# A change to a kernel

A Trainium2 kernel in Tile. Each change is traced through the code before it is run; then its result is given, and at the end why.

## The inputs

From the reference program:

~~~python
D_MODEL = 1024
BATCH = 1
SEQ = 256
DEPTH = 2
HEAD_DIM = 64
ATT_HEADS = D_MODEL // 128
ATT_WIDTH = ATT_HEADS * HEAD_DIM
DILATED_CONFIGS = ((128, 1), (512, 4), (2048, 16))
BLOCK = 128
ROPE_THETA = 10000.0
RWKV_HEAD = 64
RWKV_HEADS = D_MODEL // 128
RWKV_WIDTH = RWKV_HEADS * RWKV_HEAD
DECAY_LORA = 64
AAA_LORA = 64
GATE_LORA = 128
RWKV_COLS = 3 * RWKV_WIDTH + DECAY_LORA + AAA_LORA + GATE_LORA
GMLP_CHUNK = 128
GMLP_GROUPS = 8
GMLP_WIDTH = D_MODEL // 2
GMLP_GROUP_DIM = GMLP_WIDTH // GMLP_GROUPS
N_BRANCH = 3
IN_COLS = 3 * ATT_WIDTH + RWKV_COLS + 2 * GMLP_WIDTH + N_BRANCH * D_MODEL
D_FF = 2816
CONV_WIDTH = 3
RMS_EPS = 1e-6
LN_EPS = 1e-5
GN_EPS = 64e-5
N_HEADS = 8
KV_HEADS = 2
GROUP = N_HEADS // KV_HEADS
Q_DIM = N_HEADS * HEAD_DIM
KV_DIM = KV_HEADS * HEAD_DIM
WINDOW = 128
NUM_BUCKETS = 32
MAX_DISTANCE = 128
CONV_DIM = 512
CONV_WIDTH_2 = 31
N_BRANCHES = 2
GATE_DIM = N_BRANCHES * D_MODEL
PLE_DIM = 256
NEG_INF = -1e9
def setup_inputs(seed=0):
    out = dict(first_inputs(seed))
    for name, value in second_inputs(seed + 1).items():
        if name != "x":
            out[name + "_2"] = value
    return out
def setup_inputs(seed=0):
    import zlib
    import numpy as np
    out = dict(_drawn_inputs(seed))
    spreads = {}
    factors = {'norm_mix': 3.244,
     'rwkv_w_up': 8.0,
     'rwkv_a0': 8.0,
     'rwkv_k_k': 6.893,
     'rwkv_k_a': 5.451,
     'rwkv_gn_w': 8.0,
     'rwkv_gn_b': 8.0,
     'gmlp_ln_g': 8.0,
     'gmlp_ln_b': 8.0,
     'gmlp_b_s': 6.561,
     'ffn_conv_b': 8.0,
     'rel_bias_2': 8.0,
     'norm_ffn1_2': 5.476,
     'norm_mix_2': 6.201,
     'q_norm_2': 8.0,
     'k_norm_2': 8.0,
     'sink_2': 8.0,
     'conv_b_2': 12.279,
     'conv_ln_g_2': 20.535,
     'conv_ln_b_2': 20.197,
     'norm_ffn2_2': 6.141,
     'norm_pe_2': 64.0}
    for name, (base, spread) in spreads.items():
        noise = np.random.default_rng([zlib.crc32(name.encode()), seed]).standard_normal(out[name].shape)
        drawn = base * np.exp(spread * noise) if base else spread * noise
        out[name] = __import__('jax').numpy.asarray(drawn.astype(out[name].dtype))
    for name, factor in factors.items():
        out[name] = (out[name] * factor).astype(out[name].dtype)
    return out
~~~

## The kernel

This version passes the check below. Parts that the changes do not touch are left out, as marked.

~~~python
from contextlib import ExitStack
import math
import numpy as np
import concourse.bass as bass
import concourse.tile as tile
from concourse import mybir
F32 = mybir.dt.float32
F32R = mybir.dt.float32r
AF = mybir.ActivationFunctionType
ALU = mybir.AluOpType
AX = mybir.AxisListType
PSUM = bass.MemoryType.PSUM
DRAM = bass.MemoryType.DRAM
MUL, ADD, SUB, MAX = ALU.mult, ALU.add, ALU.subtract, ALU.max
S = 256
D = 1024
NF = 22
DEPTH = 2
NT = 511
C1 = -0.5 * math.exp(-0.5)
ADA_EVERY = 0.67
ADA_BUFS = 2
PTAPS = 7
ADA_PE = 2
FILL = {("f", 0): ((0, 0), (0, 1)), ("f", 1): ((1, 0), (1, 1))}
PBANKS = (4, 2, 2)
PACE = (0.8, 1.5)
VA = {}
VB = {}
def _cols(table, spec):
    at = 0
    for name, n in spec:
        table[name] = at
        at += n
    return at
NVA = _cols(VA, [("norm_mix", 8), ("norm_ffn", 8), ("mu", 14), ("w0", 4), ("a0", 4), ("k_k", 4), ("k_a", 4),
                 ("r_k", 4), ("gn_w", 4), ("gn_b", 4), ("cw0", 22), ("cw1", 22), ("cw2", 22), ("cb", 22), ("ada", 48), ("ln_g", 4), ("ln_b", 4)])
NVB = _cols(VB, [("norm_ffn1", 8), ("norm_mix", 8), ("norm_ffn2", 8), ("norm_pe", 8), ("qn", 4), ("kn", 1),
                 ("cw", 124), ("cb", 4), ("lg", 4), ("lb", 4)])
CA = {}
NCA = _cols(CA, [("ident", 128), ("blk", 128), ("blk2", 2), ("smask", 128), ("lev", 384), ("eye", 64), ("scan", 256),
                 ("cos", 256), ("sin", 256), ("lnc", 384), ("causal", 128)])
class K:
    def __init__(self, tc, ctx, ins):
        self.tc, self.nc, self.ins = tc, tc.nc, ins
        E = ctx.enter_context
        self.const = E(tc.tile_pool(name="const", bufs=1))
        self.xp = E(tc.tile_pool(name="xp", bufs=1))
        self.hp = E(tc.tile_pool(name="hp", bufs=17))
        self.wk = E(tc.tile_pool(name="wk", bufs=5))
        self.pm = E(tc.tile_pool(name="pm", bufs=PBANKS[0], space=PSUM))
        self.pa = E(tc.tile_pool(name="pa", bufs=PBANKS[1], space=PSUM))
        self.pr = E(tc.tile_pool(name="pr", bufs=PBANKS[2], space=PSUM))
        self.dr = E(tc.tile_pool(name="dr", bufs=1, space=DRAM))
# ... lines 55 to 63 left out
        self.ones = self.const.tile([128, 128], F32, name="ones")
        nc.vector.memset(self.ones, 1.0 / D)
        self.cols = {}
        self.ca = self.const.tile([128, NCA], F32, name="ca")
    def load_ident(self):
        self.nc.scalar.dma_start(self.ca[:, :128], self.ins["ca"][:, :128])
    def load_consts(self):
        m = CA["cos"]
        self.nc.sync.dma_start(self.ca[:, 128:m], self.ins["ca"][:, 128:m])
        self.nc.sync.dma_start(self.ca[:, m:], self.ins["ca"][:, m:])
    def c(self, name, n):
        return self.ca[:, CA[name]:CA[name] + n]
    def k(self, value):
        if value not in self.cols:
            t = self.const.tile([128, 1], F32, name=f"k{len(self.cols)}")
            self.nc.vector.memset(t, value)
            self.cols[value] = t
        return self.cols[value]
    def nm(self, p="t"):
        self.n += 1
        return f"{p}{self.n}"
    def load_x(self):
        t = self.xp.tile([128, 8, S], F32, name="x")
        for i, e in enumerate((self.nc.sync, self.nc.scalar)):
            self.tc.keep_in_program_order(e.dma_start(t[:, 4 * i:4 * i + 4, :], self.ins["x"][:, 4 * i:4 * i + 4, :]))
        return [t[:, k, :] for k in range(8)]
    def tmp(self, n=512):
        if n <= S:
            return self.wk.tile([128, S], F32, tag="t1", name=self.nm("t"), bufs=8)[:, :n]
        return self.wk.tile([128, 512], F32, tag="t2", name=self.nm("t"), bufs=4)[:, :n]
    def h1(self):
        return self.hp.tile([128, S], F32, tag="h", name=self.nm("h"))
    def ps(self):
        return self.pm.tile([128, 512], F32, tag="mm", name=self.nm("ps"))
    def rec(self):
        return self.pr.tile([128, 512], F32, tag="rec", name=self.nm("rec"))
    def aux(self):
        return self.pa.tile([128, 512], F32, tag="aux", name=self.nm("aux"))
    def ring(self, kind):
        pools = [(p, n) for p, nr, ns in self.wps for n in [nr if kind == "raw" else ns] if n]
        order = [(p, n) for r in range(max(n for _, n in pools)) for p, n in pools if r < n]
        i = self.turn[kind]
        self.turn[kind] += 1
        return order[i % len(order)]
    def wload(self, src, n):
        nc = self.nc
        step = 1024 if n % 1024 == 0 else 768
        parts = []
        for a in range(0, n, step):
            m = min(n - a, step)
            p, b = self.ring("raw")
            raw = p.tile([128, 1024], F32, tag="raw", bufs=b, name=self.nm("raw"))
            nc.sync.dma_start(raw[:, :m], src[:, a:a + m])
            p, b = self.ring("split")
            hi = p.tile([128, 1024], F32R, tag="hi", bufs=b, name=self.nm("hi"))
            lo = p.tile([128, 1024], F32R, tag="lo", bufs=b, name=self.nm("lo"))
# ... lines 120 to 123 left out
        def get(c, w=128):
            i, o = c // step, c % step
            return parts[i][0][:, o:o + w], parts[i][1][:, o:o + w]
        return get
    def run(self, products):
        for i, (out, a, b, kw) in enumerate(products):
            ins = self.nc.tensor.matmul(out, a, b, **kw)
            if i:
                self.tc.keep_in_program_order(ins)
    def tick(self, step=ADA_EVERY):
        self.due += step
        while self.due >= 1:
            self.due -= 1
            if self.bg:
                self.bg.pop(0)[1]()
    def need(self, key):
        while self.bg and self.bg[0][0] <= key:
            self.bg.pop(0)[1]()
        self.ada_flush()
    def ada_flush(self, keep=0):
        while len(self.ada_pend) > keep:
            self.ada_pend.pop(0)()
    def weights(self, pool, raw, split):
        self.wps.append((pool, raw, split))
    def mm3(self, ps, w, x, first, last):
        mm = self.nc.tensor.matmul
        mm(ps, w[0], x[0], start=first, stop=False)
        mm(ps, w[0], x[1], start=False, stop=False)
        mm(ps, w[1], x[0], start=False, stop=last)
    def fpair(self, w, x, kt, cols, ps=None):
        ps = self.ps() if ps is None else ps
        for i, c in enumerate(cols):
            for k in range(kt):
                self.mm3(ps[:, i * S:(i + 1) * S], w(c + k * 128), x[k], k == 0, k == kt - 1)
        return ps
    def fmulti(self, ws, x, kt, cols):
        ps = [[self.ps()[:, :S], self.aux()[:, :S]] for _ in ws]
        for k in range(kt):
            for w, p in zip(ws, ps):
                for i, c in enumerate(cols):
                    self.mm3(p[i], w(c + k * 128), x[k], k == 0, k == kt - 1)
        return ps
    def tpair(self, w, x, tt):
        ps = self.ps()
        mm = self.nc.tensor.matmul
        sl = slice(tt * 128, tt * 128 + 128)
        for k in range(8):
            h, l = w(k * 256, 256)
            mm(ps[:, :256], x[k][0][:, sl], h, start=k == 0, stop=False)
            mm(ps[:, :256], x[k][1][:, sl], h, start=False, stop=False)
            mm(ps[:, :256], x[k][0][:, sl], l, start=False, stop=k == 7)
        return ps
    def split(self, src, scale=None, pool=None, tag="h", **kw):
        nc = self.nc
        pool = pool or self.hp
        h = pool.tile([128, S], F32R, tag=tag, name=self.nm("h"), **kw)
        l = pool.tile([128, S], F32R, tag=tag, name=self.nm("l"), **kw)
        if scale is None:
            nc.scalar.copy(h, src)
            nc.vector.tensor_tensor(l, src, h, SUB)
        else:
            nc.scalar.activation(h, src, AF.Copy, scale=scale)
            nc.vector.scalar_tensor_tensor(l, src, scale, h, MUL, SUB)
        return h, l
    def mean_sq(self, x, scale=None, tail=False):
        nc = self.nc
        acc, last = None, None
        for k in range(8):
            sq = self.tmp(S)
            if scale is None:
                nc.scalar.square(sq, x[k])
            else:
                nc.scalar.activation(sq, x[k], AF.Square, scale=scale[:, k:k + 1])
            if k == 7 and tail:
                last = sq
                break
            if acc is not None:
                nc.vector.tensor_tensor(sq, acc, sq, ADD)
            acc = sq
        ps = self.aux()
        parts = [acc] if last is None else [acc, last]
        for t in range(2):
            for i, a in enumerate(parts):
                nc.tensor.matmul(ps[:, t:t + 1], a[:, t * 128:t * 128 + 128], self.ones[:, 0:1], start=i == 0, stop=i == len(parts) - 1)
        return ps[:, :2]
    def rms(self, x, spread=True, tail=False, both=False):
        r = self.inv_rms(self.mean_sq(x, None, tail))
        b = self.spread(r, spread)
        return (r, b) if both else b
    def inv_rms(self, ms):
        nc = self.nc
        r = self.wk.tile([128, 4], F32, tag="st", name=self.nm("rc"), bufs=4)[:, :2]
        nc.scalar.activation(r, ms, AF.Sqrt, bias=self.k(1e-6))
        nc.vector.reciprocal(r, r)
        return r
    def spread(self, r, copy=True):
        nc = self.nc
        ps = self.aux()
        for t in range(2):
            nc.tensor.matmul(ps[:, t * 128:t * 128 + 128], r[:, t:t + 1].to_broadcast([128, 128]), self.c("ident", 128), start=True, stop=True)
        if not copy:
            return ps[:, :S]
        o = self.wk.tile([128, S], F32, tag="rstd", name=self.nm("r"), bufs=2)
        nc.scalar.copy(o, ps[:, :S])
        return o
    def headsum(self, sq, n, ps=None):
        nc = self.nc
        ps = self.aux() if ps is None else ps
        for i in range(n):
            for t in range(2):
                o = (i * 2 + t) * 2
                nc.tensor.matmul(ps[:, o:o + 2], sq[:, i * S + t * 128:i * S + t * 128 + 128], self.c("blk2", 2), start=True, stop=True)
        return ps[:, :n * 4]
    def headback(self, r, i, ps):
        nc = self.nc
        for t in range(2):
            o = (i * 2 + t) * 2
            nc.tensor.matmul(ps[:, t * 128:t * 128 + 128], r[:, o * 64:o * 64 + 128], self.c("ident", 128), start=True, stop=True)
    def headrstd(self, sq, n, scale, eps, ps=None):
        nc = self.nc
        ps = self.headsum(sq, n, ps)
        m = n * 4
        v = self.wk.tile([128, 20], F32, tag="hr", name=self.nm("hv"), bufs=8)[:, :m]
        nc.vector.tensor_scalar(v, ps, scale, eps, MUL, ADD)
        r = self.wk.tile([128, 20], F32, tag="hr", name=self.nm("hr"), bufs=8)[:, :m]
        nc.scalar.sqrt(r, v)
        nc.vector.reciprocal(r, r)
        u = self.wk.tile([128, 20], F32, tag="hr", name=self.nm("hu"), bufs=8)[:, :m]
# ... lines 252 to 257 left out
class Order:
    def __init__(self, pace):
        self.pace = pace
        self.now = 0.0
        self.live = []
        self.done = set()
    def add(self, name, gen, delay=0.5):
        self.live.append([self.now + delay, len(self.live), name, gen])
    def _step(self, e):
        try:
            e[0] = max(e[0], self.now - 2.0) + self.pace * next(e[3])
        except StopIteration:
            self.live.remove(e)
            self.done.add(e[2])
    def advance(self, dt):
        self.now += dt
        while self.live:
            e = min(self.live, key=lambda q: q[0])
            if e[0] > self.now:
                break
            self._step(e)
    def finish(self, *names):
        while not all(n in self.done for n in names):
            e = min(self.live, key=lambda q: q[0])
            self.now = max(self.now, e[0])
            self._step(e)
def v3(t, a):
    return t.rearrange("p (a b) -> p a b", a=a)
def ada_task(G, l, f, mods, cact, pool):
    def run():
        nc = G.nc
        G.ada_flush(ADA_BUFS - 1)
        raw = pool.tile([128, D], F32, tag="adar", bufs=ADA_BUFS, name=G.nm("ada"))
        G.tc.keep_in_program_order(nc.sync.dma_start(raw, G.ins["w_ada"][l, f // 2, :, (f % 2) * D:(f % 2) * D + D]))
        def product():
            G.tc.keep_in_program_order(
                nc.vector.scalar_tensor_tensor(raw, raw, 1.0, cact, MUL, MUL, accum_out=mods[f // 8][:, f % 8:f % 8 + 1]))
        G.ada_pend.append(product)
    return run
class LayerA:
    def __init__(self, G, l, pool, cact, first=None, late=None, ccol=None):
        nc = G.nc
        self.G, self.l = G, l
        self.pool = p = pool
        self.vec = p.tile([128, NVA], F32, tag="vec", name=G.nm("vec"))
        (nc.sync if first is None else nc.scalar).dma_start(self.vec, G.ins["va"][l])
        self.mods = [p.tile([128, 8], F32, tag=f"mod{i}", name=G.nm("mod")) for i in range(6)]
        self.lora = p.tile([128, 2, 512], F32, tag="lora", name=G.nm("lora"), bufs=1)
        nc.gpsimd.memset(self.lora, 0.0)
        self.gup = p.tile([128, 512], F32, tag="gup", name=G.nm("gup"), bufs=1)
        if first is None:
            self.load_small()
        else:
            for k in range(8):
                for f in (8 + k, k):
                    raw = first.tile([128, D], F32, tag="ada", bufs=15, name=G.nm("raw"))
# ... lines 314 to 325 left out
    def load_small(self):
        G = self.G
        for i in range(2):
            G.nc.sync.dma_start(self.lora[64 * i:64 * i + 64, i, :], G.ins["lora"][self.l][64 * i:64 * i + 64, :])
        G.nc.sync.dma_start(self.gup, G.ins["g_up"][self.l])
    def col(self, name, i=0):
        return self.vec[:, VA[name] + i:VA[name] + i + 1]
    def cols(self, name, n):
        return self.vec[:, VA[name]:VA[name] + n]
def mod_cols(G, L, i, norm):
    nc = G.nc
    G.need((L.l, 24 * i + 15))
    sh = L.pool.tile([128, 8], F32, tag=f"sh{i}", name=G.nm("sh"))
    a = L.pool.tile([128, 8], F32, tag=f"am{i}", name=G.nm("am"))
    at = VA["ada"] + 24 * i
    for k in range(0, 8, 2):
        c = slice(k, k + 2)
        nc.vector.tensor_tensor(sh[:, c], L.mods[3 * i][:, c], L.vec[:, at + k:at + k + 2], ADD)
        nc.vector.tensor_tensor(a[:, c], L.mods[3 * i + 1][:, c], L.vec[:, at + 8 + k:at + 10 + k], ADD)
        nc.vector.scalar_tensor_tensor(a[:, c], a[:, c], 1.0, L.vec[:, VA[norm] + k:VA[norm] + k + 2], ADD, MUL)
    return a, sh
def gate_cols(G, L, i, factor):
    nc = G.nc
    G.need((L.l, 24 * i + 23))
    g = L.pool.tile([128, 8], F32, tag=f"gt{i}", name=G.nm("gt"))
    nc.vector.tensor_tensor(g, L.mods[3 * i + 2], L.vec[:, VA["ada"] + 24 * i + 16:VA["ada"] + 24 * i + 24], ADD)
    if factor != 1.0:
        nc.vector.tensor_scalar(g, g, factor, None, MUL)
    return g
def modulated(G, x, a, sh):
    nc = G.nc
    r, first = G.first_rms, G.first_rms is not None
    G.first_rms = None
# ... lines 359 to 361 left out
    for k in range(8):
# ... lines 363 to 367 left out
        else:
            nc.vector.scalar_tensor_tensor(t, x[k], a[:, k:k + 1], r, MUL, MUL)
            h, l = (G.hp.tile([128, S], F32R, tag="h", name=G.nm("h")) for _ in range(2))
# ... lines 371 to 374 left out
def halves(ps):
    return ps if isinstance(ps, list) else [ps[:, :S], ps[:, S:]]
def shifted(G, L, ps, ids, mp, tag, bufs):
    nc = G.nc
    z = mp.tile([128, 2, S], F32, tag=tag, name=G.nm("z"), bufs=bufs)
    for i, f in enumerate(ids):
        p = halves(ps)[i]
        nc.scalar.activation(z[:, i, :], p, AF.Copy, scale=L.omm[:, f:f + 1])
        nc.vector.scalar_tensor_tensor(z[:, i, 1:], p[:, :S - 1], L.col("mu", f), z[:, i, 1:], MUL, ADD)
    return z
BUFS = dict(P=1, iP=1, kkn=1, kp=1, BK=1, AR=2, bv=2, uv=8, SA=1, SR=2, BT=2, AT=1, Q=3, R=1, X=1, Y=1, ST=2, y=1)
def rwkv_pair(G, L, mp, p, zk, zr, zv, zwa, sg, out, O):
# ... lines 387 to 389 left out
    mm = nc.tensor.matmul
    act = nc.scalar.activation
    tt = nc.vector.tensor_tensor
    ts = nc.vector.tensor_scalar
    stt = nc.vector.scalar_tensor_tensor
    ident = G.c("ident", 128)
    def big(tag, shape):
        return mp.tile([128] + shape, F32, tag=tag, name=G.nm(tag), bufs=BUFS[tag])
    def ch(t):
        return t.rearrange("p (c j) -> p c j", j=64)
    def ch2(t):
        return t.rearrange("p (c t j) -> p c t j", t=2, j=64)
    th = G.tmp(S)
    ps = G.rec()
# ... lines 404 to 415 left out
    act(iP, th, AF.Exp, scale=-1.0)
# ... lines 417 to 423 left out
    rin = G.wk.tile([128, 20], F32, tag="hr", name=G.nm("rin"), bufs=8)[:, :4]
# ... lines 425 to 430 left out
    ps = G.rec()
# ... lines 432 to 436 left out
    act(kp, ag, AF.Identity, scale=L.kah[:, p:p + 1], bias=L.okah[:, p:p + 1])
# ... lines 438 to 441 left out
    BK = big("BK", [2, 4, 64])
# ... lines 443 to 445 left out
    AR = big("AR", [4, 2, 64])
# ... lines 447 to 451 left out
    Pe = G.wk.tile([128, 4], F32, tag="Pe", name=G.nm("Pe"), bufs=2)
# ... lines 453 to 456 left out
    ps = G.rec()
    rkb = mp.tile([128, 128], F32, tag="rkb", name=G.nm("rkb"), bufs=1)
# ... lines 459 to 464 left out
    UV = [big("uv", [128]) for _ in range(4)]
    ps = G.rec()
# ... lines 467 to 472 left out
    def stack(c):
        return BK[:, c // 2, 2 * (c % 2):2 * (c % 2) + 2, :]
    SA, SR = big("SA", [2, 4, 64]), big("SR", [2, 4, 64])
# ... lines 476 to 484 left out
    BT = big("BT", [4, 128])
    ps = G.rec()
# ... lines 487 to 490 left out
    WV = L.wz[p % 2]
    ps = G.rec()
# ... lines 493 to 500 left out
    AT = big("AT", [4, 64])
    at = AT.rearrange("p (t h) j -> p h t j", t=2)
    nc.vector.tensor_copy(at[64:128], SA[64:128, :, 0::2, :])
    nc.vector.tensor_copy(at[0:64], SA[0:64, :, 1::2, :])
    def lev(m):
        return G.ca[:, CA["lev"] + 64 * m:CA["lev"] + 64 * m + 64].unsqueeze(1).to_broadcast([128, 4, 64])
    yield 0.6
    Q = big("Q", [4, 64])
    tt(Q, AT, lev(0), MUL)
    tt(Q, Q, G.c("eye", 64).unsqueeze(1).to_broadcast([128, 4, 64]), ADD)
    for m in range(1, 6):
        yield 0.7
        R = big("R", [4, 64])
        nc.vector.transpose(R.rearrange("p a b -> p (a b)"), Q.rearrange("p a b -> p (a b)"))
        X = big("X", [4, 64])
        tt(X, AT, lev(m), MUL)
        yield 0.6
        ps = G.rec()
# ... lines 519 to 522 left out
        Y = big("Y", [S])
        nc.scalar.copy(Y, ps[:, :S])
        yield 0.5
        ps = G.rec()
# ... lines 527 to 532 left out
        Q = nQ
# ... lines 534 to 537 left out
    ST = None
    for c in range(4):
        bu = 64 if c % 2 == 0 else 0
        U = UV[c]
# ... lines 542 to 573 left out
        if c < 3:
            ST = nST
    ps = G.rec()
# ... lines 577 to 584 left out
    ps = G.rec()
# ... lines 586 to 589 left out
    ps = G.rec()
    mm(ps[:, :S], L.gup[:, p * 128:p * 128 + 128], sg, start=True, stop=True)
    yield 0.8
    o = mp.tile([128, S], F32, tag="yr", name=G.nm("yr"), bufs=4)
    stt(o, y, L.col("gn_b", p), ps[:, :S], ADD, MUL)
    out[p] = o
def rope(G, mp, ps):
    nc = G.nc
    tt = nc.vector.tensor_tensor
    rot = G.tmp()
    for q, s in ((0, 32), (32, 0), (64, 96), (96, 64)):
        nc.scalar.copy(rot[q:q + 32, :], ps[s:s + 32, :])
    qk = mp.tile([128, 512], F32, tag="qk", name=G.nm("qk"), bufs=2)
    tt(v3(qk, 2), v3(ps, 2), G.c("cos", S).unsqueeze(1).to_broadcast([128, 2, S]), MUL)
    tt(v3(rot, 2), v3(rot, 2), G.c("sin", S).unsqueeze(1).to_broadcast([128, 2, S]), MUL)
    tt(qk, qk, rot, ADD)
    return qk
def attention_a(G, mp, qk, V, pair, out, O):
# ... lines 608 to 610 left out
    mm = nc.tensor.matmul
    ident = G.c("ident", 128)
# ... lines 613 to 618 left out
    for sp in sps:
        sc = G.tmp(384)
        nc.vector.scalar_tensor_tensor(sc, sp[:, :384], 0.125, G.c("lnc", 384), MUL, ADD)
        st = G.wk.tile([128, 4], F32, tag="st", name=G.nm("st"), bufs=4)
# ... lines 623 to 648 left out
def mix_a(G, L, x, l, mp, pre, dbg=None):
    nc = G.nc
    mm = nc.tensor.matmul
    tt = nc.vector.tensor_tensor
    stt = nc.vector.scalar_tensor_tensor
# ... lines 654 to 658 left out
    L.omm = L.pool.tile([128, 14], F32, tag="omm", name=G.nm("omm"))
    nc.vector.tensor_scalar(L.omm, L.cols("mu", 14), -1.0, 1.0, MUL, ADD)
    L.half = L.pool.tile([128, 16], F32, tag="halfc", name=G.nm("halfc"))
    L.w0h, L.a0h, L.kah, L.okah = (L.half[:, 4 * i:4 * i + 4] for i in range(4))
# ... lines 663 to 666 left out
    L.lnb = L.pool.tile([128, 4], F32, tag="lnb", name=G.nm("lnb"))
    nc.vector.tensor_scalar(L.lnb, L.cols("ln_b", 4), float(D), None, MUL)
    def pair(i):
        return G.fpair(G.wload(w_in[l, i], 2048), h, 8, (0, 1024))
    L.wz = [mp.tile([128, 4, 128], F32, tag=f"wz{i}", name=G.nm("wz")) for i in range(2)]
    for t in L.wz:
        nc.gpsimd.memset(t, 0.0)
    O = Order(PACE[0])
# ... lines 675 to 680 left out
    act(sg, zgg, AF.Tanh, scale=0.5)
    nc.vector.tensor_scalar(sg, sg, 0.5, 0.5, MUL, ADD)
    yr, ya, yg = [None] * 4, [None] * 4, [None] * 4
    zkr, zv = {}, {}
    V = [mp.tile([128, 512], F32, tag="V", name=G.nm("V"), bufs=2) for _ in range(2)]
    gv = []
    gu = []
    def z_kr(p):
        zkr[p] = shifted(G, L, pair(6 + p) if p else first[1], (4 + p, p), mp, "zkr", 3)
        O.advance(cost)
    def z_v(j):
        z = shifted(G, L, first[2] if j == 0 and len(first) > 2 else pair(10 + j), (8 + 2 * j, 9 + 2 * j), mp, "zv", 1)
        zv[2 * j], zv[2 * j + 1] = z[:, 0, :], z[:, 1, :]
        O.advance(cost)
    def start(p):
        O.add(f"r{p}", rwkv_pair(G, L, mp, p, zkr[p][:, 0, :], zkr[p][:, 1, :], zv[p], zwa, sg, yr, O), 1.0)
    def values(i):
        w = G.wload(w_in[l, 4 + i], 2048)
        for t in range(2):
            ps = G.tpair(w, h, t)
            nc.scalar.copy(V[t][:, i * 256:i * 256 + 256], ps[:, :256])
            O.advance(cost / 2)
    def heads(i):
        qk = rope(G, mp, pair(i))
        O.add(f"a{i}", attention_a(G, mp, qk, V, i, ya, O), 2.5)
        O.advance(cost)
    def gmlp_v():
        gv.extend(mp.tile([128, 512], F32, tag="V", name=G.nm("gv"), bufs=2) for _ in range(2))
        for i in range(2):
            w = G.wload(w_in[l, 15 + i], 2048)
            for t in range(2):
                ps = G.tpair(w, h, t)
                act(gv[t][:, i * 256:i * 256 + 256], ps[:, :256], AF.Gelu_apprx_tanh)
                O.advance(cost / 2)
    def gmlp_u(i):
        u = mp.tile([128, 2, S], F32, tag="qk", name=G.nm("gu"), bufs=2)
        act(u, v3(pair(13 + i), 2), AF.Gelu_apprx_tanh)
        gu.append(u)
        O.advance(cost)
    def gmlp_bias():
        for w in wst:
            tt(w, w, G.c("causal", 128).unsqueeze(1).to_broadcast([128, 4, 128]), MUL)
        yield 1.5
        for p in range(4):
            ps = G.aux()
            G.run([(ps[64 * g:64 * g + 64, :128], G.ones[:, :64], wst[p // 2][:, 2 * (p % 2) + g, :], dict(start=True, stop=True)) for g in range(2)])
            yield 0.7
            stt(bsp[:, p, :], ps[:, :128], L.lnb[:, p:p + 1], bsp[:, p, :], MUL, ADD)
    def gmlp_norm(t):
        st = G.wk.tile([128, 6], F32, tag="bn", name=G.nm("bn"), bufs=2)
        nc.vector.bn_stats(st, gv[t])
        ag = G.wk.tile([128, 4], F32, tag="ag", name=G.nm("ag"), bufs=2)
        nc.vector.bn_aggr(ag[:, 0:2], st)
        yield 1.0
        act(ag[:, 2:3], ag[:, 1:2], AF.Sqrt, bias=G.k(1e-5))
        yield 0.5
        nc.vector.reciprocal(ag[:, 2:3], ag[:, 2:3])
        nc.vector.tensor_scalar(gv[t], gv[t], ag[:, 0:1], ag[:, 2:3], SUB, MUL)
    def gmlp_out():
        for p in range(4):
            ps = G.aux()
            for t in range(2):
                for g in range(2):
                    mm(ps[64 * g:64 * g + 64, t * 128:t * 128 + 128], gv[t][:, (2 * p + g) * 64:(2 * p + g) * 64 + 64],
                       wst[p // 2][:, 2 * (p % 2) + g, :], start=True, stop=True)
            yield 0.8
            s = G.tmp(S)
            stt(v3(s, 2), v3(ps[:, :S], 2), L.col("ln_g", p), bsp[:, p, :].unsqueeze(1).to_broadcast([128, 2, 128]), MUL, ADD)
            tt(s, s, gu[p // 2][:, p % 2, :], MUL)
            yg[p] = G.split(s, pool=mp, tag="ys", bufs=9)
    merged = [None] * 4
    def gates(n):
        out = []
        for dp in range(4):
            g = mp.tile([128, 512], F32, tag="gate", name=G.nm("gate"), bufs=4)
            act(g, pair(17 + 4 * n + dp), AF.Tanh, scale=0.5)
            out.append(g)
            O.advance(cost)
        return out
    def branch(n, y, gate):
        for dp in range(4):
            if dp % 2 == 0:
                w = G.wload(G.ins["w_branch"][l, n, dp // 2], 2048)
            ps = G.fpair(w, y, 4, ((dp % 2) * 1024, (dp % 2) * 1024 + 512))
            if merged[dp] is None:
                merged[dp] = mp.tile([128, 512], F32, tag="mg", name=G.nm("mg"), bufs=4)
                stt(merged[dp], gate[dp], 1.0, ps, ADD, MUL)
            else:
                stt(gate[dp], gate[dp], 1.0, ps, ADD, MUL)
                tt(merged[dp], merged[dp], gate[dp], ADD)
            O.advance(cost / 2)
# ... lines 772 to 781 left out
    bsp = mp.tile([128, 4, 128], F32, tag="bsp", name=G.nm("bsp"), bufs=1)
# ... lines 783 to 787 left out
    wst = [mp.tile([128, 2, S], F32, tag="zkr", name=G.nm("ws"), bufs=3).rearrange("p a (b j) -> p (a b) j", b=2) for _ in range(2)]
# ... lines 789 to 805 left out
    O.finish("go")
    branch(2, yg, gate)
    gate = gates(1)
    O.finish("r0", "r1", "r2", "r3")
# ... lines 810 to 816 left out
    for dp in range(4):
        w = G.wload(G.ins["w_out"][l, dp], 2048)
        for i in range(2):
            ps = G.ps()
            G.fpair(w, ms, 8, (1024 * i,), ps)
            o = x[2 * dp + i]
            stt(o, ps[:, :S], gt[:, 2 * dp + i:2 * dp + i + 1], x[2 * dp + i], MUL, ADD)
            out.append(o)
    if dbg:
        dbg(locals())
    return out
def down(G, s, w_out, x, evac):
    out = []
    for d in range(8):
        ps = G.ps()
        for c in range(2):
            w = G.wload(w_out[d, c], 11 * 128)
            for k in range(11):
                G.mm3(ps[:, :S], w(k * 128), s[c * 11 + k], c + k == 0, c == 1 and k == 10)
        o = x[d]
        evac(d, o, ps[:, :S])
        out.append(o)
    return out
def ffn_a(G, L, x, l, mp, hook):
    nc = G.nc
    stt = nc.vector.scalar_tensor_tensor
    am, sh = mod_cols(G, L, 1, "norm_ffn")
    h = modulated(G, x, am, sh)
# ... lines 845 to 847 left out
    for f in range(NF):
        if f == 8:
            hook()
        ps = first[f] if f < 2 else G.fpair(G.wload(G.ins["ffn_up"][l, f], 2048), h, 8, (0, 1024))
        a, g = halves(ps)
        t = G.tmp(S)
        nc.scalar.activation(t, a, AF.Identity, scale=L.col("cw2", f), bias=L.col("cb", f))
        stt(t[:, 1:], a[:, :S - 1], L.col("cw1", f), t[:, 1:], MUL, ADD)
        stt(t[:, 2:], a[:, :S - 2], L.col("cw0", f), t[:, 2:], MUL, ADD)
        nc.scalar.activation(t, t, AF.Gelu_apprx_tanh)
        nc.vector.tensor_tensor(t, t, g, MUL)
        s.append(G.split(t, pool=mp, tag="s", bufs=46))
    gt = gate_cols(G, L, 1, 1.0)
    return down(G, s, G.ins["ffn_down"][l], x, lambda d, o, ps: stt(o, ps, gt[:, d:d + 1], x[d], MUL, ADD))
class LayerB:
    def __init__(self, G, l, pool):
        nc = G.nc
        self.vec = pool.tile([128, NVB], F32, tag="vecb", name=G.nm("vec"))
        nc.sync.dma_start(self.vec, G.ins["vb"][l])
        self.sink = pool.tile([128, 8], F32, tag="sink", name=G.nm("sink"))
        nc.sync.dma_start(self.sink, G.ins["sink"][l].to_broadcast([128, 8]))
    def col(self, name, i=0):
        return self.vec[:, VB[name] + i:VB[name] + i + 1]
def norm_b(G, L, x, norm):
    xs = [G.split(x[k], L.col(norm, k)) for k in range(8)]
    return xs, G.rms(x)
def ffn_b(G, xs, r, x, w_in, w_out, mp):
# ... lines 875 to 878 left out
        ps = G.fpair(G.wload(w_in[f], 2048), xs, 8, (0, 1024))
# ... lines 880 to 884 left out
        s.append(G.split(sg, pool=mp, tag="s", bufs=46))
    return down(G, s, w_out, x, lambda d, o, ps: nc.vector.scalar_tensor_tensor(o, ps, 0.5, x[d], MUL, ADD))
def bias_rows(G, pool):
    nc = G.nc
    oh = pool.tile([128, 512], F32, tag="pj", name="onehot", bufs=5)[:33, :]
    nc.sync.dma_start(oh, G.ins["onehot"])
    rel = pool.tile([33, 8], F32, tag="rel", name="rel")
    nc.vector.memset(rel, -1e9)
    nc.sync.dma_start(rel[0:32, :], G.ins["rel_bias"])
    sk = G.dr.tile([128, 512], F32, name="skew")
    ps = G.aux()
    rel16 = pool.tile([33, 128], F32, tag="rel16", name="rel16")
    nc.vector.tensor_copy(v3(rel16, 16), rel.unsqueeze(1).to_broadcast([33, 16, 8]))
    nc.tensor.matmul(ps, rel16, oh, start=True, stop=True)
    t = pool.tile([128, 512], F32, tag="pj", name="ohb", bufs=5)
# ... lines 900 to 902 left out
def bias_table(G, pool, sk):
    bias = pool.tile([128, 8, 2, 256], F32, tag="bias", name="bias")
    for q in range(2):
        for a in range(0, 128, 16):
            src = bass.AP(tensor=sk.tensor, offset=sk.offset + 127 - a + (128 if q == 0 else 0), ap=[[8 * 512 - 1, 16], [512, 8], [1, 256]])
            G.nc.gpsimd.dma_start(bias[a:a + 16, :, q, :], src)
    return bias
def attention_b(G, mp, qn, kn, V, bias, sink, j, out, O):
    while j >= 2 and f"t{j - 2}" not in O.done:
        yield 0.5
    nc = G.nc
    mm = nc.tensor.matmul
    tt = nc.vector.tensor_tensor
    act = nc.scalar.activation
    ident = G.c("ident", 128)
    scs, pts = [], []
    sps = [G.aux() for _ in range(2)]
# ... lines 920 to 922 left out
    for kv in range(2):
        h = 4 * kv + j
        sp = sps[kv]
        sc = mp.tile([128, 512], F32, tag="sc", name=G.nm("sc"), bufs=4)
        nc.vector.scalar_tensor_tensor(sc, sp, 0.125, bias[:, h, :, :].rearrange("p a b -> p (a b)"), MUL, ADD)
        st = G.wk.tile([128, 8], F32, tag="stb", name=G.nm("st"), bufs=4)
        nc.vector.tensor_reduce(st[:, 0:2], v3(sc, 2), AX.X, MAX)
        nc.vector.tensor_scalar(st[:, 0:2], st[:, 0:2], sink[:, h:h + 1], -1.0, MAX, MUL)
        for q in range(2):
            act(sc[:, q * S:(q + 1) * S], sc[:, q * S:(q + 1) * S], AF.Exp, bias=st[:, q:q + 1], accum_out=st[:, 2 + q:3 + q])
        act(st[:, 4:6], st[:, 0:2], AF.Exp, bias=sink[:, h:h + 1])
        scs.append((sc, st))
    yield 2.5
    for sc, st in scs:
        tt(st[:, 2:4], st[:, 2:4], st[:, 4:6], ADD)
        nc.vector.reciprocal(st[:, 2:4], st[:, 2:4])
        for q in range(2):
            act(sc[:, q * S:(q + 1) * S], sc[:, q * S:(q + 1) * S], AF.Copy, scale=st[:, 2 + q:3 + q])
    yield 1.5
    for sc, st in scs:
        tp = G.aux()
        for q in range(2):
            for t in range(2):
                nc.tensor.transpose(tp[:, t * S + q * 128:t * S + q * 128 + 128], sc[:, q * S + t * 128:q * S + t * 128 + 128], ident)
        yield 0.5
        pt = mp.tile([128, 512], F32, tag="pt", name=G.nm("pt"), bufs=2)
# ... lines 949 to 957 left out
def mix_b(G, L, x, l, mp, bias, dbg=None):
    nc = G.nc
    mm = nc.tensor.matmul
    tt = nc.vector.tensor_tensor
    stt = nc.vector.scalar_tensor_tensor
    act = nc.scalar.activation
    ident = G.c("ident", 128)
    O = Order(PACE[1])
    cost = 5.2
    xs = [G.split(x[k], L.col("norm_mix", k)) for k in range(8)]
    rc, r = G.rms(x, both=True)
    rb = r.unsqueeze(1).to_broadcast([128, 2, S])
    cwh = L.pool.tile([128, 124], F32, tag="cwh", name=G.nm("cwh"))
    nc.vector.tensor_scalar(cwh, L.vec[:, VB["cw"]:VB["cw"] + 124], 0.5, None, MUL)
    lh = L.pool.tile([128, 8], F32, tag="lh", name=G.nm("lh"))
    nc.vector.tensor_scalar(lh, L.vec[:, VB["lg"]:VB["lg"] + 8], 0.5, None, MUL)
    def pair(i):
        return G.fpair(G.wload(G.ins["w_in_2"][l, i], 2048), xs, 8, (0, 1024))
    r4 = mp.tile([128, 8], F32, tag="r4", name=G.nm("r4"))
    nc.vector.tensor_copy(v3(r4[:, 0:4], 2), rc.unsqueeze(2).to_broadcast([128, 2, 2]))
    tt(r4[:, 4:8], r4[:, 0:4], r4[:, 0:4], MUL)
    def headnorm(sq, n):
        ps = G.headsum(sq, n)
        yield 0.8
        m = n * 4
        v, w, u = (G.wk.tile([128, 20], F32, tag="hr", name=G.nm("hv"), bufs=8)[:, :m] for _ in range(3))
# ... lines 984 to 996 left out
    V = []
    ya = [None] * 4
    def heads():
        for t in range(2):
            ps = G.aux()
            nc.tensor.transpose(ps[:, :128], qs[2][:, 1, t * 128:t * 128 + 128], ident)
            v = mp.tile([128, 128], F32, tag="Vb", name=G.nm("V"), bufs=2)
            act(v, ps[:, :128], AF.Copy, scale=rc[:, t:t + 1])
            V.append(v)
        for i in (2, 0, 1):
            n = 2 if i < 2 else 1
            sq = G.tmp(n * S)
            nc.scalar.square(sq, qs[i][:, :n, :].rearrange("p a b -> p (a b)"))
# ... lines 1010 to 1013 left out
            for m in range(n):
                G.headback(w, m, ps[:, m * S:(m + 1) * S])
            yield 0.8
            for m in range(n):
                stt(qs[i][:, m, :], qs[i][:, m, :], L.col("qn", 2 * i + m) if i < 2 else L.col("kn"), ps[:, m * S:(m + 1) * S], MUL, MUL)
            if i < 2:
                for j in (2 * i, 2 * i + 1):
                    O.add(f"h{j}", attention_b(G, mp, qs[j // 2][:, j % 2, :], qs[2][:, 0, :], V, bias, L.sink, j, ya, O), 0.6 + 4.0 * (j % 2))
    for i in (2, 0, 1):
        q = mp.tile([128, 2, S], F32, tag="q", name=G.nm("q"), bufs=3)
        nc.scalar.copy(q.rearrange("p a b -> p (a b)"), pair(i))
        qs.append(q)
        O.advance(cost)
    qs = qs[1:] + qs[:1]
    O.add("q", heads(), 0.5)
    cy = [None] * 4
    pmu = []
    def conv(i, t):
        act(t[:, S:], t[:, S:], AF.Tanh, scale=0.5)
        cp = mp.tile([128, S + 30], F32, tag="cp", name=G.nm("cp"), bufs=3)
        nc.vector.memset(cp[:, 0:15], 0.0)
        nc.vector.memset(cp[:, S + 15:], 0.0)
        yield 0.5
        stt(cp[:, 15:S + 15], t[:, S:], 1.0, t[:, :S], ADD, MUL)
        dg = []
        yield 1.0
        ps = G.rec()
        for jj in range(PTAPS):
            d = mp.tile([128, 128], F32, tag="dg", name=G.nm("dg"), bufs=4)
            act(d, ident, AF.Copy, scale=cwh[:, jj * 4 + i:jj * 4 + i + 1])
            mm(ps[:, :S], d, cp[:, jj:jj + S], start=jj == 0, stop=jj == PTAPS - 1)
        yield 0.5 * PTAPS
        y = mp.tile([128, S], F32, tag="cy", name=G.nm("cy"), bufs=4)
        act(y, ps[:, :S], AF.Identity, bias=L.col("cb", i))
        for jj in range(PTAPS, 31):
            stt(y, cp[:, jj:jj + S], cwh[:, jj * 4 + i:jj * 4 + i + 1], y, MUL, ADD)
            yield 0.6
        cy[i] = y
    for i in range(4):
        t = mp.tile([128, 512], F32, tag="cvg", name=G.nm("t"), bufs=1)
        tt(v3(t, 2), v3(pair(3 + i), 2), rb, MUL)
        O.add(f"c{i}", conv(i, t), 0.6)
        O.advance(cost)
    gates = []
    for dp in range(8):
        g = mp.tile([128, 512], F32, tag="gateb", name=G.nm("gate"), bufs=8)
        tt(v3(g, 2), v3(pair(7 + dp), 2), rb, MUL)
        act(g, g, AF.Tanh, scale=0.5)
        gates.append(g)
        O.advance(cost)
    yc = [None] * 4
    def norm():
        ps = G.rec()
        for i in range(4):
            mm(ps[:, :S], G.ones, cy[i], start=i == 0, stop=i == 3)
        yield 0.6
        for i in range(4):
            stt(cy[i], ps[:, :S], -2.0, cy[i], MUL, ADD)
        ps = G.rec()
        for i in range(4):
            sq = G.tmp(S)
            nc.scalar.square(sq, cy[i])
            mm(ps[:, :S], G.ones, sq, start=i == 0, stop=i == 3)
        yield 2.0
        rs = mp.tile([128, S], F32, tag="crs", name=G.nm("crs"), bufs=1)
        act(rs, ps[:, :S], AF.Sqrt, scale=2.0, bias=G.k(1e-5))
        yield 0.5
        nc.vector.reciprocal(rs, rs)
        for i in range(4):
            stt(cy[i], cy[i], lh[:, i:i + 1], rs, MUL, MUL)
            th = G.tmp(S)
            act(th, cy[i], AF.Tanh, bias=lh[:, 4 + i:5 + i])
            act(cy[i], cy[i], AF.Identity, bias=lh[:, 4 + i:5 + i])
            yield 0.6
            stt(cy[i], th, 1.0, cy[i], ADD, MUL)
            yc[i] = G.split(cy[i], pool=mp, tag="ysb", bufs=16)
    O.finish("h0", "h1", "h2", "h3", "c0", "c1", "c2", "c3")
    O.add("n", norm())
    for dp in range(4):
        if dp % 2 == 0:
            w = G.wload(G.ins["w_mix"][l, 0, dp // 2], 2048)
        m = gates[dp]
        stt(m, m, 1.0, G.fpair(w, ya, 4, ((dp % 2) * 1024, (dp % 2) * 1024 + 512)), ADD, MUL)
        O.advance(cost / 2)
    O.finish("n")
    for dp in range(4):
        if dp % 2 == 0:
            w = G.wload(G.ins["w_mix"][l, 1, dp // 2], 2048)
        g = gates[4 + dp]
        stt(g, g, 1.0, G.fpair(w, yc, 4, ((dp % 2) * 1024, (dp % 2) * 1024 + 512)), ADD, MUL)
        tt(g, g, gates[dp], ADD)
    ms = [G.split(gates[4 + d // 2][:, (d % 2) * S:(d % 2) * S + S]) for d in range(8)]
    out = []
    for dp in range(4):
        w = G.wload(G.ins["w_o"][l, dp], 2048)
        for i in range(2):
            ps = G.ps()
            G.fpair(w, ms, 8, (1024 * i,), ps)
            o = x[2 * dp + i]
            stt(o, ps[:, :S], 0.5, x[2 * dp + i], MUL, ADD)
            out.append(o)
    if dbg:
        dbg(locals())
    return out
def project(G, mp, parts, tag="pj"):
    nc = G.nc
    def tile(dt=F32):
        return mp.tile([128, 512], dt, tag=tag, name=G.nm("pj"), bufs=5 if tag == "pj" else 4)
    for l in sorted({l for l, _ in parts}):
        hs = [h for q, h in parts if q == l]
        if l not in G.pj:
            G.pj[l] = G.dr.tile([4, 128, 512], F32, name=f"proj{l}")
        pt, hi, lo = tile(), tile(F32R), tile(F32R)
# ... lines 1127 to 1137 left out
def pe_b(G, L, x, l, pj, last):
    nc = G.nc
    tt = nc.vector.tensor_tensor
    stt = nc.vector.scalar_tensor_tensor
    xs = [G.split(x[k], L.col("norm_pe", k)) for k in range(8)]
    r = G.rms(x)
    rb = r.unsqueeze(1).to_broadcast([128, 2, S])
    out = []
    for dp in range(4):
        w = G.wload(G.ins["w_gate"][l, dp], 2048)
        for n in ((0, 1),) if not (last and dp == 3) else ((0,), (1,)):
            m = len(n) * S
            ps = G.fpair(w, xs, 8, [1024 * i for i in n])
            g = G.tmp()[:, :m]
            tt(v3(g, len(n)), v3(ps[:, :m], len(n)), rb[:, :len(n)], MUL)
            nc.scalar.activation(g, g, AF.Tanh, scale=0.5)
            stt(g, g, 1.0, pj[dp][:, n[0] * S:n[0] * S + m], ADD, MUL)
            for i in n:
                o = x[2 * dp + i]
                stt(o, g[:, (i - n[0]) * S:(i - n[0] + 1) * S], 0.5, x[2 * dp + i], MUL, ADD)
                if last:
                    nc.sync.dma_start(G.outs["out"][:, 2 * dp + i, :], o)
                out.append(o)
    return out
def build(tc, ins, outs, stages="AB", depth=DEPTH, dbg=None):
    with ExitStack() as ctx:
        G = K(tc, ctx, ins)
        G.outs = outs
        nc = G.nc
        G.weights(ctx.enter_context(tc.tile_pool(name="wpa", bufs=1)), 3, 4)
        x = []
        LB = nf = sk = pre = None
        def load_x():
            x.extend(G.load_x())
        if "A" in stages:
            with tc.tile_pool(name="la", bufs=2) as lp, tc.tile_pool(name="lc", bufs=1) as lc:
                cact = lc.tile([128, D], F32, name="cact")
                pre = []
                def load_w(i):
                    pre.append(G.wload(ins["w_in"][0, i], 2048))
                with tc.tile_pool(name="st", bufs=1) as sp:
                    G.weights(sp, 3, 2)
                    ccol = sp.tile([128, 8], F32, name="ccol")
# ... lines 1181 to 1187 left out
                    def late(k):
                        if k in (1, 2):
                            load_w({1: 12, 2: 6}[k])
                    L = [LayerA(G, 0, lp, cact, sp, late, ccol)]
                    G.wps.pop()
                L[0].load_small()
                G.load_consts()
                for l in range(depth):
                    with tc.tile_pool(name=f"ma{l}", bufs=1) as mp:
                        x = mix_a(G, L[l], x, l, mp, pre, dbg)
                        pre = None
                    with tc.tile_pool(name=f"fa{l}", bufs=1) as mp, tc.tile_pool(name=f"wxa{l}", bufs=1) as wx:
# ... lines 1200 to 1202 left out
                        def hook():
                            nonlocal sk, LB, nf
                            if l > 0:
                                return
                            sk = bias_rows(G, mp)
                            LB = LayerB(G, 0, G.const)
                            nf = G.const.tile([128, 16], F32, name="nf")
                            nc.sync.dma_start(nf[:, :8], ins["norm_final"])
                            nc.vector.tensor_tensor(nf[:, 8:], nf[:, :8], LB.vec[:, VB["norm_ffn1"]:VB["norm_ffn1"] + 8], MUL)
                        x = ffn_a(G, L[l], x, l, mp, hook)
                        G.wps.pop()
        else:
            G.load_ident()
            load_x()
            G.load_consts()
            with tc.tile_pool(name="la", bufs=1) as lp:
                sk = bias_rows(G, lp)
            LB = LayerB(G, 0, G.const)
# ... lines 1221 to 1226 left out
        lp = ctx.enter_context(tc.tile_pool(name="lb", bufs=1))
        G.weights(ctx.enter_context(tc.tile_pool(name="wpb", bufs=1)), 3, 2)
        for l in range(depth):
            if l:
                LB = LayerB(G, l, lp)
            LB.pool = lp
            with tc.tile_pool(name=f"fb1{l}", bufs=1) as mp:
                if l == 0 and "A" in stages:
# ... lines 1235 to 1237 left out
                    t = G.wk.tile([128, 4], F32, tag="st", name=G.nm("rc"), bufs=4)
# ... lines 1239 to 1244 left out
                    for k in range(8):
                        nc.vector.scalar_tensor_tensor(x[k], x[k], nf[:, k:k + 1], b1, MUL, MUL)
                else:
                    xs, r = norm_b(G, LB, x, "norm_ffn1")
                if l == 0:
                    bias = bias_table(G, lp, sk)
                x = ffn_b(G, xs, r, x, ins["ffn1_in"][l], ins["ffn1_out"][l], mp)
            with tc.tile_pool(name=f"mb{l}", bufs=1) as mp:
                x = mix_b(G, LB, x, l, mp, bias, dbg)
            with tc.tile_pool(name=f"pe{l}", bufs=1) as pp:
                with tc.tile_pool(name=f"fb2{l}", bufs=1) as mp:
# ... lines 1256 to 1258 left out
                    pj = [pp.tile([128, 512], F32, tag="pj", name=G.nm("pj"), bufs=4) for _ in range(4)]
# ... lines 1260 to 1263 left out
def _feat(v):
    v = np.asarray(v)
    return np.swapaxes(v.reshape(v.shape[:-1] + (-1, 128)), -1, -2)
def _tok(x):
    return np.ascontiguousarray(x.T.reshape(-1, 128, x.shape[0]).transpose(1, 0, 2))
def _tiles(w):
    L, k, f = w.shape
    return w.reshape(L, k // 128, 128, f // 128, 128).transpose(0, 3, 2, 1, 4)
def _pairs(t):
    L, n, _, kt, _ = t.shape
    return np.ascontiguousarray(t.reshape(L, n // 2, 2, 128, kt, 128).transpose(0, 1, 3, 2, 4, 5)).reshape(L, n // 2, 128, -1)
def _down(w):
    L = w.shape[0]
    return np.ascontiguousarray(w.reshape(L, 2, 11, 128, 8, 128).transpose(0, 4, 1, 3, 2, 5)).reshape(L, 8, 2, 128, 1408)
def _up(w):
    t = _tiles(w)
    t = np.stack([t[:, :NF], t[:, NF:]], axis=2)
    return np.ascontiguousarray(t.transpose(0, 1, 3, 2, 4, 5)).reshape(w.shape[0], NF, 128, 2048)
def _consts():
    c = np.zeros((128, NCA), np.float32)
    def put(name, v):
        c[:, CA[name]:CA[name] + v.shape[1]] = v
    p = np.arange(128)
    put("ident", np.eye(128))
    put("blk", (p[:, None] // 64 == p[None, :] // 64) / 64.0)
    put("blk2", (p[:, None] // 64 == np.arange(2)[None, :]) * 1.0)
# ... lines 1290 to 1308 left out
def _onehot():
    rel = np.arange(NT) - 255
    n = np.abs(rel)
    nf = np.maximum(n, 1).astype(np.float32)
    large = 8 + (np.log(nf / np.float32(8)) / np.float32(math.log(16)) * np.float32(8)).astype(np.int32)
    large = np.minimum(large, 15)
    b = np.where(rel > 0, 16, 0) + np.where(n < 8, n, large)
    b = np.where(n <= 128, b, 32)
    oh = np.zeros((33, 512), np.float32)
    oh[b, np.arange(NT)] = 1.0
    oh[32, 511] = 1.0
    return oh
def arrays(**i):
    i = {k: np.asarray(v) for k, v in i.items()}
    L = DEPTH
# ... lines 1324 to 1336 left out
    def tm(a):
        return i["w_in"][:, :, a:a + 256].reshape(L, 8, 128, 256).transpose(0, 2, 1, 3).reshape(L, 128, 2048)
# ... lines 1339 to 1373 left out
def kernel(**inputs):
    import concourse.bacc as bacc
    from concourse.bass_utils import run_bass_kernel_spmd
    nc = bacc.Bacc("TRN2", target_bir_lowering=False, num_devices=1)
    host = {f"in_{k}": np.ascontiguousarray(v) for k, v in arrays(**inputs).items()}
    ins = {k[3:]: nc.dram_tensor(k, v.shape, mybir.dt.from_np(v.dtype), kind="ExternalInput").ap() for k, v in host.items()}
    out = nc.dram_tensor("out_0", (128, 8, S), F32, kind="ExternalOutput").ap()
    with tile.TileContext(nc) as tc:
        build(tc, ins, {"out": out})
    r = run_bass_kernel_spmd(nc, [host], core_ids=[0])
    got = r.results[0]["out_0"]
    return np.ascontiguousarray(got.transpose(1, 0, 2).reshape(D, S).T).reshape(1, S, D)
~~~

## The check

Each version is built for the chip and then run in the instruction-level simulator with its race detector on. The run must end, and the outputs must be finite and agree with the reference within bounds. A version can fail by a data race, a semaphore race, a deadlock, NaN or inf, wrong values, a read of memory that it has not written, or a refusal by the build. The simulator fills memory that was never written with NaN and refuses most reads of bytes that still belong to an earlier tile. Tile gives a tile its slot at its first write; tiles of one tag take their slots in the order in which the code first writes them, while other ready work may be reordered; a deadlock over slots is found when the kernel is built.

## Change 1, to the kernel above

~~~diff
--- before.py
+++ after.py
@@ -20,7 +20,7 @@
 C1 = -0.5 * math.exp(-0.5)
 ADA_EVERY = 0.67
 ADA_BUFS = 2
-PTAPS = 7
+GTAPS = 8
 ADA_PE = 2
 FILL = {("f", 0): ((0, 0), (0, 1)), ("f", 1): ((1, 0), (1, 1))}
 PBANKS = (4, 2, 2)
@@ -1035,19 +1035,26 @@
         nc.vector.memset(cp[:, S + 15:], 0.0)
         yield 0.5
         stt(cp[:, 15:S + 15], t[:, S:], 1.0, t[:, :S], ADD, MUL)
-        dg = []
+        def wt(jj):
+            return cwh[:, jj * 4 + i:jj * 4 + i + 1]
+        def other(jj):
+            if jj == 31 - GTAPS:
+                act(yg, cp[:, jj:jj + S], AF.Copy, scale=wt(jj))
+            else:
+                u = mp.tile([128, S], F32, tag="cyt", name=G.nm("cyt"), bufs=1)
+                act(u, cp[:, jj:jj + S], AF.Copy, scale=wt(jj))
+                nc.gpsimd.tensor_tensor(yg, yg, u, ADD)
         yield 1.0
-        ps = G.rec()
-        for jj in range(PTAPS):
-            d = mp.tile([128, 128], F32, tag="dg", name=G.nm("dg"), bufs=4)
-            act(d, ident, AF.Copy, scale=cwh[:, jj * 4 + i:jj * 4 + i + 1])
-            mm(ps[:, :S], d, cp[:, jj:jj + S], start=jj == 0, stop=jj == PTAPS - 1)
-        yield 0.5 * PTAPS
         y = mp.tile([128, S], F32, tag="cy", name=G.nm("cy"), bufs=4)
-        act(y, ps[:, :S], AF.Identity, bias=L.col("cb", i))
-        for jj in range(PTAPS, 31):
-            stt(y, cp[:, jj:jj + S], cwh[:, jj * 4 + i:jj * 4 + i + 1], y, MUL, ADD)
+        acc, yg = y, mp.tile([128, S], F32, tag="cyg", name=G.nm("cyg"), bufs=2)
+        act(acc, cp[:, 0:S], AF.Identity, scale=wt(0), bias=L.col("cb", i))
+        rest = list(range(31 - GTAPS, 31))
+        for jj in range(1, 31 - GTAPS):
+            if rest and jj % 2:
+                other(rest.pop(0))
+            stt(acc, cp[:, jj:jj + S], wt(jj), acc, MUL, ADD)
             yield 0.6
+        tt(y, acc, yg, ADD)
         cy[i] = y
     for i in range(4):
         t = mp.tile([128, 512], F32, tag="cvg", name=G.nm("t"), bufs=1)
~~~

### Trace

1. The diff, in order.
 - Constants: `PTAPS = 7` goes and `GTAPS = 8` arrives.
 - `conv`: `dg = []` goes; helpers `wt(jj)` and `other(jj)` arrive. `other` writes `yg` (tag `cyg`) or `u` (tag `cyt`, bufs=1), then adds on gpsimd.
 - `conv`: the `G.rec()` bank, the `dg` tiles (bufs=4), seven matmuls and `yield 0.5 * PTAPS` go.
 - `conv`: `y` (tag `cy`, bufs=4) is now seeded by ACT from tap 0. `yg` is a [128,256] tile, tag `cyg`, bufs=2.
 - Tap loop: `range(1, 23)` on `acc`, with `other(rest.pop(0))` at odd jj; then `tt(y, acc, yg, ADD)`.

2. Is any name left dangling? Every printed use of `PTAPS` was inside the removed block. `other` is called only after `acc, yg = y, mp.tile(...)`, so its closure is bound. `wt(jj)` slices `cwh`, written by the `tensor_scalar` early in `mix_b`. This closes.

3. Are all 31 taps counted once? Tap 0 is in the seed `act(acc, cp[:, 0:S], AF.Identity, scale=wt(0), bias=...)`, and taps 1..22 are in the stt loop. `rest` is 23..30. Odd jj runs 1,3,...,21, eleven chances for eight pops: jj=1 pops 23 (31-8=23, so `yg` is written), jj=3 pops 24, jj=9 pops 27, jj=15 pops 30. The last slice is `cp[:, 30:286]`, and `cp` is 286 wide. Arithmetic and bounds agree.

4. Operands: `nc.gpsimd.tensor_tensor(yg, yg, u, ADD)` has only SBUF fp32 operands. The Trainium skill's GPSIMD page bars PSUM only, and none is used. Port sharing with VectorE costs time. The cross-engine orders ACT→gpsimd→DVE are accesses to Tile tiles, so Tile supplies the waits. Consecutive gpsimd adds into `yg` use the same partitions, so the same cores.

5. Space: `dg` frees 4·512 = 2048 bytes per partition; `cyg` adds 2·1024 and `cyt` adds 1024. Net growth is 1024 bytes. The growth is small and the full pool total is not formed here. One `rec` user fewer in PSUM.

6. Slots: are two `cyg` slots enough? Each conv holds `yg` from jj=1 until the final `tt(y, acc, yg, ADD)`, after jj=22. The interleaving comes from `Order` with pace 1.5, and `cost = 5.2` per `O.advance`. The rule is `e[0] = max(e[0], now-2) + 1.5*next`. Take time 0 at the addition of c0.
 - Advance to 5.2: c0 due 0.6 runs its prologue → 3.95, then forms cp → 5.45.
 - Advance to 10.4 (floor 8.4): c0 runs jj=1, writing `cyg` tile #1 → 9.3; jj=2 → 10.2; jj=3 → 11.1. c1 reaches 10.65.
 - Advance to 15.6 (floor 13.6): c1 jj=1 writes `cyg` tile #2 → 14.5; c0 jj=4,5,6 → 16.3; c1 jj=2,3 → 16.3; c2 reaches 15.85.
 - Advance to 20.8 (floor 18.8): c2 jj=1 comes first and writes `cyg` tile #3, while c0 has only reached jj=6.
 Other jobs (`q`, `h*`) share the queue but do not change these due times.

7. Is the third tile alone fatal? It needs the slot of c0's `yg`, released by c0's final add. That add is later in the code, but other ready work may be reordered, so c0's remaining stts could still proceed. A wait on `cyg` by itself does not close a cycle. The question moves to what c0's completion needs.

8. c0's completion needs its `u` tiles for jj=7,9,11,13,15, all from tag `cyt` with one slot. Continuing the advance to 20.8: c2 → 19.7; c0 runs jj=7 → 19.7, c1 jj=4 → 19.7. At 19.7: c0 jj=8, c1 jj=5, c2 jj=2, each → 20.6. At 20.6: c0 jj=9, c1 jj=6, c2 jj=3, each → 21.5. Thus c2's first `u` (jj=3) is written in code before c0's `u` for jj=11, 13 and 15, which come only in later advances. The margin does not rest on the tie: c0's jj=11 is at least two more steps away.

9. First writes within a tag keep code order, so `cyt` goes to c2's `u` before c0's jj=11 `u`. That slot is released only when `nc.gpsimd.tensor_tensor(yg, yg, u, ADD)` of c2 has read it. This add reads c2's `yg`, written by `act(yg, cp[...])`, which waits for c0's `cyg` slot. c0's `yg` is released after its gpsimd adds for jj=11,13,15 and `tt(y, acc, yg, ADD)`. Those adds need `u` tiles queued behind c2's `u`. The chain is: c2 `u` slot → c2 `yg` write → c0 final add → c0 jj=11 `u` → c2 `u` slot. It is a closed cycle, and no reordering of other work breaks it. Could c1's slot serve c2 instead? c1 is at jj=6 at that point and needs `u` tiles for jj=7..15, also behind c2's; so this closes the same way.

10. `cp` (bufs=3): c3's memset waits for c0's last tap read at jj=22. Formerly nothing of c0 stood behind c3's blocked work. Now, in the next advance (to 26.0, floor 24.0), c3 starts at 21.05 → jj=1 → 24.9, → 25.8 and its jj=3 `u` is written then, ahead of c0's `u` for jj=13. c3's `u` reads c3's `cp`, which needs c0's `cp` released: a second cycle of the same kind, met later.

11. Remaining: `cy` has four slots for four convs, and `norm` reads them after `O.finish(...,"c3")`. `cvg` (bufs=1) is released by the unchanged stt into `cp`. Neither adds a fault.

12. Weighing: values, bounds, operands and names hold. The certain fault is the slot cycle between `cyg` (2 slots, up to four live convs) and `cyt` (1 slot shared across interleaved generators). It follows from the code order, not from timing on the chip, and slot cycles are found while the kernel is built. The forecast is a deadlock at build, before any run.

Verdict before the run: it deadlocks (chance of passing: 4 in 100).

### Result

The version deadlocked.

~~~text
DeadlockException: Deadlock detected!
Tile cwh4158_23685 (needed by I-23686, InstTensorScalarPtr from kernel.py::971) is waiting for a slot of tag 'cwh' of pool 'lb' (bufs=1); all of that tag's slots are held by cwh2977_16496.
Tile lh4159_23687 (needed by I-23688, InstTensorScalarPtr from kernel.py::973) is waiting for a slot of tag 'lh' of pool 'lb' (bufs=1); all of that tag's slots are held by lh2978_16498.
Tile cp3060_17023 (needed by I-17024, InstMemset from kernel.py::1034) is waiting for a slot of tag 'cp' of pool 'mb0' (bufs=3); all of that tag's slots are held by cp3017_16766, cp3029_16842, cp3046_16936.
Tile cyg3059_17018 (needed by I-17020, InstActivation from kernel.py::1042) is waiting for a slot of tag 'cyg' of pool 'mb0' (bufs=2); all of that tag's slots are held by cyg3028_16837, cyg3045_16931.
Tile cyt3080_17135 (needed by I-17136, InstActivation from kernel.py::1045) is waiting for a slot of tag 'cyt' of pool 'mb0' (bufs=1); all of that tag's slots are held by cyt3068_17054.
Tile hi3293_18383 (needed by I-18385, InstTensorCopy from kernel.py::120) is waiting for a slot of tag 'hi' of pool 'wpa' (bufs=4); all of that tag's slots are held by hi3253_18155, hi3261_18221, hi3264_18227, hi3285_18319.
Tile hi3296_18389 (needed by I-18391, InstTensorCopy from kernel.py::120) is waiting for a slot of tag 'hi' of pool 'wpb' (bufs=2); all of that tag's slots are held by hi3256_18161, hi3288_18325.
Tile raw3348_18654 (needed by I-18655, InstDMACopy from kernel.py::116) is waiting for a slot of tag 'raw' of pool 'wpa' (bufs=3); all of that tag's slots are held by raw3292_18381, raw3300_18445, raw3308_18509.
Tile raw3351_18660 (needed by I-18661, InstDMACopy from kernel.py::116) is waiting for a slot of tag 'raw' of pool 'wpb' (bufs=3); all of that tag's slots are held by raw3295_18387, raw3303_18451, raw3311_18515.
If the tiles on a line above must be live at the same time, raise bufs= for their tag or give some of them another tag.
[cut]
~~~

## Trying a fix

Steps 9 and 10 found it: `cyg3059` lacks a slot beside `cyg3028` and `cyg3045`, `cyt3080` waits on `cyt3068`, `cp3060` on three `cp` tiles. A repair must keep a blocked conv's `u` behind the convs it waits for; a guard in `conv` needs no space.

~~~diff
--- before.py
+++ after.py
@@ -1046,4 +1046,6 @@
                 nc.gpsimd.tensor_tensor(yg, yg, u, ADD)
         yield 1.0
+        while any(cy[q] is None for q in range(i - 1)):
+            yield 0.5
         y = mp.tile([128, S], F32, tag="cy", name=G.nm("cy"), bufs=4)
         acc, yg = y, mp.tile([128, S], F32, tag="cyg", name=G.nm("cyg"), bufs=2)
~~~

c2 now writes `yg` and `u` in code only after c0's final add, c3 only after those of c0 and c1. At most two convs use `cyg` and `cyt` at once, and c3's wait for `cp` no longer precedes any `u` of c0. c0 and c1 never wait, so the guards end. No bytes are added. Left over: a fault that the deadlock hid, such as a rounding bound or space; the arithmetic looks sound. Chance of passing: 90 in 100.

The patched version passed the check.

The run confirms that no slot cycle is left; the patched version was not run on a chip. The patch cures the fault. In code order it gives up the interleaving of conv 2's tap loop with conv 0's, and of conv 3's with those of conv 0 and conv 1, although the tap steps into `y` use neither `cyg` nor `cyt`. The "must" of the try is too strict: a tag of its own for each conv's `u` could mend the slot cycle without that order, if there were space for the added slots. "c3's wait for `cp` no longer precedes any `u` of c0" is false: that memset stands above the guard; c3's `u` is what moves.

## Why change 1 failed

The rule is the check's: tiles of one tag are first written in code order, so with one slot no older conv's `u` may overtake a younger conv's `u` that stands ahead of it in code. Here conv 2's `u` held that slot until its add could run. Before the change, each conv wrote and read its `dg` tiles in one step of its generator, ahead of its tap loop. No younger conv could put a `dg` between them, and the tap loop took no further scratch tile.

On a chip. The build stops while the instructions are being ordered, so no program exists and nothing reaches a chip.

The trace in hindsight. The forecast of a deadlock at build was right. Steps 6, 8 and 9 decided it. The message settles that both tags were full. Step 10's second cycle, through conv 3's `cp`, fits the waiting `cp` tile and its three holders; the patched version lacks it, since conv 3 forms `yg` and its `u` tiles only once `cy[0]` and `cy[1]` are set, after conv 0's last `u` at jj=15. Step 5 formed no pool total, but the result reports no lack of space.

To carry over. When a change adds scratch tags inside interleaved generators, list the first writes of each tag in the order in which the generators' steps run. Check that a younger generator blocked on one tag cannot hold, or stand ahead in line for, a slot of another tag that an older one needs before it can release the first.
